# A change to a kernel

A Trainium2 kernel in raw Bass. Each change is traced through the code before it is run; then its result is given, and at the end why.

## The inputs

From the reference program:

~~~python
D_MODEL = 2048
BATCH = 1
SEQ = 256
DEPTH = 1
HEAD_DIM = 128
MOBA_HEADS = D_MODEL // (2 * HEAD_DIM)
MOBA_BLOCK = 256
MOBA_TOPK = 3
MOBA_Q_CHUNK = 64
DIFF_HEADS = D_MODEL // (4 * HEAD_DIM)
DIFF_V_DIM = 2 * HEAD_DIM
DIFF_Q_BLOCK = 128
ROT_DIM = HEAD_DIM // 4
ROPE_THETA = 500000.0
D_FF = 4 * D_MODEL
PLE_DIM = 256
NORM_EPS = 1e-6
MOBA_WIDTH = MOBA_HEADS * HEAD_DIM
DIFF_QK_WIDTH = DIFF_HEADS * 2 * HEAD_DIM
DIFF_V_WIDTH = DIFF_HEADS * DIFF_V_DIM
IN_WIDTH = 3 * MOBA_WIDTH + 2 * DIFF_QK_WIDTH + DIFF_V_WIDTH + 2 * D_MODEL
F32 = jnp.float32
D_MIX = D_MODEL
MLSTM_HEADS = 4
MLSTM_HEAD_DIM = (D_MIX // 2) // MLSTM_HEADS
MLSTM_WIDTH = MLSTM_HEADS * MLSTM_HEAD_DIM
MLSTM_CHUNK = 64
FOX_HEADS = 8
FOX_HEAD_DIM = (D_MIX - MLSTM_WIDTH) // FOX_HEADS
FOX_WIDTH = FOX_HEADS * FOX_HEAD_DIM
FOX_BLOCK = 128
D_FF_2 = ((8 * D_MODEL // 3 + 255) // 256) * 256
CONV_WIDTH = 3
EPS = 1e-6
IN_TOTAL = sum(IN_SIZES)
_drawn_inputs = setup_inputs
def setup_inputs(seed=0):
    out = dict(first_inputs(seed))
    for name, value in second_inputs(seed + 1).items():
        if name != "x":
            out[name + "_2"] = value
    return out
def setup_inputs(seed=0):
    import zlib
    import numpy as np
    out = dict(_drawn_inputs(seed))
    spreads = {}
    factors = {'diff_subln_g': 3.875,
     'g_mix_post': 4.005,
     'g_mlp_pre': 4.309,
     'g_mlp_post': 5.126,
     'g_ple_pre': 8.0,
     'g_ple_post': 5.414,
     'mix_norm_g_2': 6.448,
     'mlstm_out_g_2': 47.173,
     'fox_q_g_2': 8.0,
     'fox_k_g_2': 8.0,
     'ffn_norm_g_2': 6.694,
     'conv_b_2': 8.0,
     'ple_norm_g_2': 64.0,
     'p_2': 2.802,
     'w_ple_gate_2': 4.215,
     'w_ple_proj_2': 2.804}
    for name, (base, spread) in spreads.items():
        noise = np.random.default_rng([zlib.crc32(name.encode()), seed]).standard_normal(out[name].shape)
        drawn = base * np.exp(spread * noise) if base else spread * noise
        out[name] = __import__('jax').numpy.asarray(drawn.astype(out[name].dtype))
    for name, factor in factors.items():
        out[name] = (out[name] * factor).astype(out[name].dtype)
    return out
~~~

## The kernel

This version passes the check below. Parts that the changes do not touch are left out, as marked.

~~~python
from contextlib import ExitStack
import numpy as np
import concourse.bass as bass
from concourse import mybir
F32 = mybir.dt.float32
F32R = mybir.dt.float32r
ALU = mybir.AluOpType
ACT = mybir.ActivationFunctionType
P = 128
TOK = 256
DM = 2048
KT = DM // P
COL = 256
WIDE = 512
RING = 4
HALF = 4
LEAD = 3
# ... lines 18 to 24 left out
CONST_COLS = {}
def constants():
    parts, at = [], 0
# ... lines 28 to 64 left out
class At:
    def __init__(self, name, i=0, per_g=0, per_u=0, g=0, u=0, outer_turn=0, outer_units=0, outer_cross=0):
        self.g, self.u = G0[name] + g, U0[name] + u
        self.turn = i * (per_g // RING) + outer_turn
        self.units = i * per_u + outer_units
        self.cross = self.u - WIDE0[name]
        self.cross_units = i * per_u + outer_cross
    def halves(self, m):
        return 2 * self.g + m + 2 * RING * self.turn
    def unit(self, u):
        return self.u + u + self.units
    def crossed(self, u):
        return self.cross + u + self.cross_units
# ... lines 78 to 86 left out
    first, outer = chain.n, chain.dyn
# ... lines 88 to 109 left out
def two_blocks(nc, a, out):
# ... lines 111 to 118 left out
    X1 = sb("X1", [P, KT, 2, TOK], F32R)
    X2 = sb("X2", [P, KT, 2, TOK], F32R)
    G = sb("G", [P, KT, TOK])
    E = sb("E", [P, KT, TOK])
# ... lines 123 to 129 left out
    gain_rows = sb("gain_rows", [P, 2, WIDE])
# ... lines 131 to 140 left out
    G_tok, E_tok = (b[:, :, :].rearrange("p k t -> p (k t)").rearrange("p (q d) -> p q d", q=2) for b in (G, E))
    t_tok = t[:, :, :, :].rearrange("p a b c -> p (a b c)").rearrange("p (q c) -> p q c", q=2)
# ... lines 143 to 151 left out
    G_MAX, G_FLOOR, G_DECAY = G[:, 0:4, :], G[:, 4:8, :], G[:, 8:16, :]
    def const(name, rows=P):
        lo, hi = CONST_COLS[name]
        return con[0:rows, lo:hi]
    ident, mask, mask_t, tri = (const(n) for n in ("ident", "mask", "mask_t", "tri_ones"))
# ... lines 157 to 160 left out
    pw = ctx.enter_context(nc.psum_tensor("pw", [P, 4, 512], F32))
# ... lines 162 to 168 left out
    def vec(name, k):
        c = col[name]
        return cols[:, bass.ds(c + k, 1)]
# ... lines 172 to 177 left out
    gain_row_landed, gain_used = [sem(f"gain_row_landed{k}") for k in range(2)], sem("gain_used")
# ... lines 179 to 181 left out
    hi_done, lo_done, half_used = sem("hi_done"), sem("lo_done"), sem("half_used")
    cross_done, evac_done = sem("cross_done"), sem("evac_done")
    x_turned, eps_ready, zeros_ready = sem("x_turned"), sem("eps_ready"), sem("zeros_ready")
# ... lines 185 to 187 left out
    tile_made, tile_summed, tile_sums, tile_root, tile_norm, tile_h = (
        sem(n) for n in ("tile_made", "tile_summed", "tile_sums", "tile_root", "tile_norm", "tile_h"))
    h_ready = sem("h_ready")
    x1_hi, x1_ready = sem("x1_hi"), sem("x1_ready")
# ... lines 192 to 195 left out
    sig_done, gated, ple_gated, out_ready = (sem(n) for n in ("sig_done", "gated", "ple_gated", "out_ready"))
# ... lines 197 to 207 left out
    def plan(units):
        rows = []
        for u, (form, op, k0, counts) in enumerate(units):
            for q, n in enumerate(counts):
                rows.append((u, form, op, k0 + sum(counts[:q]), n, q == 0, q == len(counts) - 1))
        return rows
    full1 = ("features", X1, 0, (4, 4, 4, 4))
    tokens1 = ("tokens", X1, 0, (4, 4, 4, 4))
    wide1, wide2 = ("wide", X1, 0, 8 * (2,)), ("wide", X2, 0, 8 * (2,))
    MIX = plan([full1, full1, tokens1, full1])
# ... lines 218 to 231 stand in the diff
    @block.sync
    def _(sp):
        def load(at, g, source):
            k = at.g + g
            if not (isinstance(at.turn, int) and k + RING * at.turn < RING):
                sp.wait_ge(lo_done, at.halves(2 * g) - 2 * RING + 2)
            tiles = source.shape[0] // P
            dst = raw[:, k % RING, :, :].rearrange("p k c -> p (k c)")[:, 0:tiles * source.shape[1]]
            sp.dma_start(dst.rearrange("p (k c) -> p k c", k=tiles),
                         source.rearrange("(k p) c -> p k c", p=P)).then_inc(raw_landed[k % RING], 16)
        def wide(at, g, w, col0, row0=0, rows=2048):
            for q in range(rows // 512):
                load(at, g + q, w[bass.ds(row0 + q * 512, 512), bass.ds(col0, WIDE)])
        def unit(at, g, w, col0, row0=0, rows=2048):
            step = rows // 2 if rows >= 1536 else rows
            for q in range(rows // step):
                load(at, g + q, w[bass.ds(row0 + q * step, step), bass.ds(col0, COL)])
# ... lines 249 to 288 left out
        def square(name, w):
            def body(i):
                s = At(name, i, 8, 2)
                for u in range(2):
                    wide(s, 4 * u, w, i * (2 * WIDE) + u * WIDE)
            loop(sp, Chain(None), 2, 0, body)
# ... lines 295 to 299 left out
        def ffn1(b):
            def up(i):
                s = At("ffn1", i, 4, 2, outer_turn=b * 8, outer_units=b * 12, outer_cross=b * 8)
                for u in range(2):
                    unit(s, 2 * u, a["w_up"][0], b * 2048 + i * 512 + u * COL)
            def down(i):
                s = At("ffn1", i, 8, 2, g=16, u=8, outer_turn=b * 8, outer_units=b * 12, outer_cross=b * 8)
                for u in range(2):
                    wide(s, 4 * u, a["w_down"][0], i * (2 * WIDE) + u * WIDE, row0=b * 2048)
# ... lines 309 to 315 stand in the diff
            for u, c in enumerate((0, 1024, 2048, 3072)):
                unit(s, 2 * u, w_in2, c + i * COL)
        loop(sp, Chain(None), 4, 0, mlstm)
        def fox(i):
            s = At("fox", i, 12, 6)
            for q in range(2):
                for u, c in enumerate((4104, 5128, 6152)):
                    unit(s, 6 * q + 2 * u, w_in2, c + q * COL + i * (2 * COL))
        loop(sp, Chain(None), 2, 0, fox)
        square("out2", a["w_out_2"][0])
# ... lines 326 to 345 left out
        def leave(ready, q, c0, c1):
            sp.wait_ge(out_ready, ready)
# ... lines 348 to 354 left out
    def _(pool):
        steps = Chain(pool_steps)
        def gain_row(j, gain):
            pool.dma_start(gain_rows[:, j % 2, :], a[gain][0][(j % 4) * WIDE:(j % 4) * WIDE + WIDE].partition_broadcast(P)).then_inc(gain_row_landed[j % 2], 16)
# ... lines 359 to 375 left out
        for j in range(6, 12):
            pool.wait_ge(gain_used, j - 5)
            gain_row(j, "g_mlp_post" if j < 8 else "g_ple_post")
        for u in range(4):
            pool.wait_ge(evac_done, U0["proj2"] + u + 1)
            pool.dma_start(ple_kept[:, u * WIDE:u * WIDE + WIDE].rearrange("(q p) c -> p q c", p=P), E_tok[:, :, u * WIDE:u * WIDE + WIDE]).then_inc(ple_left, 16)
# ... lines 382 to 398 left out
    def _(act):
        steps = Chain(act_steps)
        A = nc.scalar.activation
        def hi(at, m):
            k = 2 * at.g + m + LEAD
            if isinstance(at.turn, int) and k + 8 * at.turn in (0, 2):
                act.wait_ge(first_half_landed[k // 2], 16)
            else:
                act.wait_ge(raw_landed[(k // 2) % RING], 16 * (k // 2 // RING + 1) + 16 * at.turn)
            if not (isinstance(at.turn, int) and k + 8 * at.turn < RING):
                act.wait_ge(half_used, k - RING + 1 + 8 * at.turn)
            A(split[:, k % RING, :, 0, :], raw[:, (k // 2) % RING, HALF * (k % 2):HALF * (k % 2) + HALF, :], ACT.Copy).then_inc(hi_done, 1)
        def evac(at, m, u):
# ... lines 412 to 432 stand in the diff
        def row(r, bank, dst):
            act.wait_ge(row_done, r)
            A(dst, pw[:, bank, 0:TOK], ACT.Copy).then_inc(row_ready, 1)
        def square(k, c, tokens, tiles=(0, 1)):
            for q in tiles:
                if squared(k) or c or q:
                    act.wait_ge(squares, squared(k) + 2 * c + q)
                A(junk[:, :], tokens(q), ACT.Square, accum_out=norm_sq[:, k, q, c:c + 1]).then_inc(squares, 1)
        def square_h(k, c):
            square(k, c, lambda q: h[:, q, columns(c)])
        def gained_hi(e, c, gain):
            for pair in range(2):
                act.wait_ge(x_turned, turned(e) + 2 * c + pair + 1)
                for k in range(2):
                    kt = 4 * c + 2 * pair + k
                    ins = A(X1[:, kt, 0, :], pw[:, 2 * (c % 2) + pair, k * TOK:k * TOK + TOK], ACT.Copy, scale=vec(gain, kt))
                ins.then_inc(x1_hi, 1)
# ... lines 450 to 452 left out
        for c in range(4):
            act.wait_ge(x_landed[c], 16)
            for kt in range(4 * c, 4 * c + 4):
                ins = A(X1[:, kt, 0, :], G[:, kt, :], ACT.Copy, scale=vec("g_mix_pre", kt))
                if kt % 2:
                    ins.then_inc(x1_hi, 1)
            if c < LEAD:
                hi(At("moba"), c - LEAD)
        def set_up_steps(m):
# ... lines 462 to 464 left out
            if m == 5:
                act.wait_ge(sums_done, 1)
                A(rn[:, 0, :], pw[:, 0, 0:TOK], ACT.Sqrt, bias=eps_col, scale=1.0 / DM).then_inc(root_done, 1)
# ... lines 468 to 477 left out
        def copy_pt(k, heads):
            for hh in range(heads):
                act.wait_ge(probs_turned, k + hh + 1)
                A(PT[:, hh, :], pw[:, hh, 0:384], ACT.Copy).then_inc(pt_ready, 1)
        def o_heads(k, tile):
            for hh in range(2):
                act.wait_ge(pv_done, k + hh + 1)
                A(X2[:, bass.ds(tile + hh, 1), 0, :], pw[:, 2 + hh, 0:TOK].unsqueeze(1), ACT.Copy).then_inc(o_hi, 1)
# ... lines 486 to 488 left out
        def o_norm(n):
            act.wait_ge(o_sums, n + 1)
            A(rn[:, 0, :], pw[:, 1, 0:TOK], ACT.Sqrt, bias=eps_col, scale=1.0 / 256).then_inc(o_root, 1)
# ... lines 492 to 552 left out
        def plain(name, rows, g=0, u=0, per=(4, 2), **outer):
# ... lines 554 to 572 left out
        def proj_unit(at, u, g0):
            if u % 2 == 0:
                act.wait_ge(pair_used, g0 + u // 2 + 1)
            else:
                act.wait_ge(half_used, at.halves(u) + 1)
            act.wait_ge(evac_done, at.unit(u))
            s = (at.u + u) % 2
            A(E_tok[:, :, columns(u)], ps[:, 2 * s:2 * s + 2, :], ACT.Copy).then_inc(evac_done, 1)
# ... lines 581 to 592 left out
        def ffn1(b):
            first = isinstance(b, int) and b == 0
            outer = dict(outer_turn=b * 8, outer_units=b * 12, outer_cross=b * 8)
            def up(i):
                s = At("ffn1", i, 4, 2, **outer)
                def after(m):
# ... lines 599 to 611 left out
                    if m in ((6, 7) if first and isinstance(i, int) else (3, 7)):
# ... lines 613 to 615 left out
                        A(X2[:, bass.ds(4 * i + 2 * u, 2), 0, :], t[:, (s.u + u) % 2], ACT.Copy).then_inc(hid_hi, 1)
                each_half(s, TWO, after)
            def last_down(i):
                s = At("ffn1", i, 8, 2, g=16, u=8, **outer)
                def after(m):
                    if m % 8 == 7:
                        n = 2 * i + m // 8
                        act.wait_ge(evac_done, s.unit(m // 8) + 1)
                        square(3, n, lambda q: G_tok[:, q, columns(n)])
                each_half(s, DOWN, after)
            def end_by_tiles(s):
                last = lambda q: G_tok[:, q, columns(3)]
                for m in range(13):
                    hi(s, m)
                    if m == 7:
                        act.wait_ge(evac_done, s.unit(0) + 1)
                        square(3, 2, lambda q: G_tok[:, q, columns(2)])
                act.wait_ge(tile_summed, 1)
                square(3, 3, last, (0,))
                act.wait_ge(tile_sums, 1)
# ... lines 636 to 646 stand in the diff
                up(0)
            loop(act, steps, 4, 0, up, start=int(first))
            if isinstance(b, int) and b == 3:
                last_down(0)
                end_by_tiles(At("ffn1", 1, 8, 2, g=16, u=8, **outer))
            else:
                loop(act, steps, 2, 0, plain("ffn1", DOWN, 16, 8, (8, 2), **outer))
        ffn1(0)
        act.wait_ge(gate_w_landed, 96)
        A(gate_split[:, :, 0, :], gate_w[:, :, :], ACT.Copy).then_inc(gate_split_hi, 1)
        loop(act, steps, 3, 0, ffn1, start=1)
        ffn1(3)
        def gate_unit(at, m, u, n, free, tokens_used):
            act.wait_ge(half_used, at.halves(m) + 1)
            act.wait_ge(evac_done, at.unit(u))
            if tokens_used:
                act.wait_ge(free, tokens_used)
            s = (at.u + u) % 2
            k = 4 if free is ple_gated else 8
            for q in range(2):
                ins = A(t_tok[:, q, :], ps[:, 2 * s + q, :], ACT.Sigmoid, scale=norm_col[:, k, q:q + 1])
                if q == 0 and free is out_ready:
                    ins.then_inc(sig_done, 1)
            return ins
        def gate1(i):
# ... lines 672 to 703 stand in the diff
        s = At("proj2")
        proj_unit(s, 0, 2)
        proj_unit(s, 1, 2)
        hi(s, 1)
        gained_hi(4, 0, "mix_norm_g_2")
        proj_unit(s, 2, 2)
        hi(s, 2)
        proj_unit(s, 3, 2)
        gained_hi(4, 1, "mix_norm_g_2")
# ... lines 713 to 743 left out
        def mlstm(i):
            s = At("mlstm", i, 8, 4)
            first = isinstance(i, int)
            def after(m):
# ... lines 748 to 761 left out
                if m == 15:
                    act.wait_ge(evac_done, s.unit(3) + 1)
# ... lines 764 to 871 left out
        def last_gate(s):
            bank = 2 * ((s.u + 1) % 2)
            act.wait_ge(evac_done, s.unit(1))
            act.wait_ge(out_ready, 6)
            act.wait_ge(tile_made, 2)
            A(t_tok[:, 0, :], ps[:, bank, :], ACT.Sigmoid, scale=norm_col[:, 8, 0:1]).then_inc(sig_done, 1)
            act.wait_ge(half_used, s.halves(15) + 1)
            A(t_tok[:, 1, 0:TOK], ps[:, bank + 1, 0:TOK], ACT.Sigmoid, scale=norm_col[:, 8, 1:2]).then_inc(sig_done, 1)
            A(t_tok[:, 1, TOK:512], ps[:, bank + 1, TOK:512], ACT.Sigmoid, scale=norm_col[:, 8, 1:2]).then_inc(sig_done, 1)
        def gate2(i):
            s = At("gate2", i, 8, 2)
            def after(m):
# ... lines 884 to 890 left out
                if m % 8 == 7:
# ... lines 892 to 896 left out
                    else:
                        gate_unit(s, m, m // 8, n, out_ready, 2 * n).then_inc(evac_done, 1)
# ... lines 899 to 902 left out
    def _(dve):
        steps = Chain(dve_steps)
        TT, STT = nc.vector.tensor_tensor, nc.vector.scalar_tensor_tensor
        def settled():
            dve.wait_ge(dve_steps, steps.done())
        def lo(at, m):
            k = 2 * at.g + m + LEAD
            dve.wait_ge(hi_done, k + 1 + 8 * at.turn)
            TT(split[:, k % RING, :, 1, :], raw[:, (k // 2) % RING, HALF * (k % 2):HALF * (k % 2) + HALF, :],
               split[:, k % RING, :, 0, :], ALU.subtract).then_inc(lo_done, 1)
# ... lines 913 to 916 left out
        def evac_normed(at, u, dst, norm=rn[:, 1, :]):
# ... lines 918 to 927 left out
            steps.step(nc.vector.tensor_scalar(dst[:, 0, :], dst[:, 0, :], norm_col[:, k, 0:1], None, ALU.mult))
            nc.vector.tensor_scalar(dst[:, 1, :], dst[:, 1, :], norm_col[:, k, 1:2], None, ALU.mult).then_inc(evac_done, 1)
        def evac_values(at, u, k):
# ... lines 931 to 947 stand in the diff
            s = (at.u + u) % 2
# ... lines 949 to 957 stand in the diff
            dve.wait_ge(squares, squared(k) + 8)
            nc.vector.tensor_reduce(norm_ms[:, k, :], norm_sq[:, k, :, :], mybir.AxisListType.X, ALU.add).then_inc(sums_done, 1)
# ... lines 960 to 963 left out
        def norm_diagonal(k):
            for q in range(2):
                ins = nc.vector.tensor_scalar(diag[:, q, :], ident, norm_col[:, k, q:q + 1], None, ALU.mult)
            ins.then_inc(diag_ready, 1)
        def add_normed(k, c, src):
            for q in range(2):
                ins = STT(h[:, q, columns(c)], src(q), norm_col[:, k, q:q + 1], h[:, q, columns(c)], ALU.mult, ALU.add)
            ins.then_inc(h_ready, 1)
        def add_normed_tile(c, q, done):
            STT(h[:, q, columns(c)], G_tok[:, q, columns(c)], norm_col[:, 3, q:q + 1], h[:, q, columns(c)], ALU.mult, ALU.add).then_inc(done, 1)
        def of_G(c):
            return lambda q: G_tok[:, q, columns(c)]
        def of_t(q):
# ... lines 977 to 980 left out
        def apply_gain(k, n, dst):
            row = gain_row(2 * k - 2 + n)
            dve.wait_ge(squares, squared(k) + 2 * n + 2)
            TT(dst, G_tok[:, :, columns(n)], row, ALU.mult).then_inc(gain_used, 1)
# ... lines 985 to 987 left out
        for c in range(4):
            for kt in range(4 * c, 4 * c + 4):
                if kt % 2 == 0:
                    dve.wait_ge(x1_hi, kt // 2 + 1)
                ins = STT(X1[:, kt, 1, :], G[:, kt, :], vec("g_mix_pre", kt), X1[:, kt, 0, :], ALU.mult, ALU.subtract)
                if kt % 2:
                    ins.then_inc(x1_ready, 1)
# ... lines 995 to 1141 left out
        def branch(i):
            s = At("branch", i, 8, 6)
            def after(m):
# ... lines 1145 to 1150 left out
                pair = bass.ds(4 * i + 2 * n, 2)
# ... lines 1152 to 1207 left out
        def ffn1(b):
            first = isinstance(b, int) and b == 0
            last = isinstance(b, int) and b == 3
            outer = dict(outer_turn=b * 8, outer_units=b * 12, outer_cross=b * 8)
            def up(i):
                s = At("ffn1", i, 4, 2, **outer)
                def after(m):
# ... lines 1215 to 1223 left out
                    if m in ((6, 7) if first and isinstance(i, int) else (3, 7)):
# ... lines 1225 to 1229 left out
                        STT(tile, tile, 0.0, tile, ALU.max, ALU.mult).then_inc(hid_done, 1)
                        dve.wait_ge(hid_hi, k + 1)
                        TT(X2[:, bass.ds(4 * i + 2 * u, 2), 1, :], tile, X2[:, bass.ds(4 * i + 2 * u, 2), 0, :], ALU.subtract).then_inc(hid_ready, 1)
                each_half(s, TWO, after)
            def down(i):
                s = At("ffn1", i, 8, 2, g=16, u=8, **outer)
                def after(m):
# ... lines 1237 to 1239 left out
                    if m % 8 == 7:
# ... lines 1241 to 1244 left out
                        else:
                            dve.wait_ge(evac_done, s.unit(u))
                            TT(dst, dst, wide_sums(s, m, u), ALU.add).then_inc(evac_done, 1)
                each_half(s, DOWN, after)
            def end_by_tiles(s):
                bank = 2 * ((s.u + 1) % 2)
                cs = columns(3)
                for m in range(13):
# ... lines 1253 to 1256 left out
                    if m == 7:
                        dve.wait_ge(evac_done, s.unit(0))
                        TT(G_tok[:, :, columns(2)], G_tok[:, :, columns(2)], wide_sums(s, m, 0), ALU.add).then_inc(evac_done, 1)
                dve.wait_ge(evac_done, s.unit(1))
                dve.wait_ge(tile_made, 1)
                TT(G_tok[:, 0, cs], G_tok[:, 0, cs], ps[:, bank, :], ALU.add).then_inc(tile_summed, 1)
                dve.wait_ge(gain_row_landed[1], 16 * 4)
                dve.wait_ge(tile_summed, 1)
                steps.step(TT(t_tok[:, 0, :], G_tok[:, 0, cs], gain_rows[:, 1, :], ALU.mult))
                dve.wait_ge(squares, squared(3) + 7)
                nc.vector.tensor_reduce(norm_ms[:, 3, 0:1], norm_sq[:, 3, 0:1, :], mybir.AxisListType.X, ALU.add).then_inc(tile_sums, 1)
                dve.wait_ge(tile_root, 1)
                nc.vector.reciprocal(norm_col[:, 3, 0:1], norm_root[:, 3, 0:1]).then_inc(tile_norm, 1)
# ... lines 1270 to 1291 stand in the diff
            if last:
                down(0)
                end_by_tiles(At("ffn1", 1, 8, 2, g=16, u=8, **outer))
# ... lines 1295 to 1298 left out
        TT(gate_split[:, :, 1, :], gate_w[:, :, :], gate_split[:, :, 0, :], ALU.subtract).then_inc(gate_split_lo, 1)
        loop(dve, steps, 3, 8, ffn1, start=1)
        ffn1(3)
# ... lines 1302 to 1331 stand in the diff
        norm_sum(5)
        dve.wait_ge(ple_gated, 4)
        apply_gain(5, 3, t_tok)
        norm_inverse(5)
        dve.wait_ge(gain_used, 8)
        s = At("proj2")
        add_normed(5, 0, of_G(0))
        add_normed(5, 1, of_G(1))
        gained_lo(4, 0, "mix_norm_g_2")
# ... lines 1341 to 1347 left out
        def gate_steps(m):
# ... lines 1349 to 1354 left out
            if m == 5:
# ... lines 1356 to 1363 left out
                STT(GR[0:16, 3], GR[0:16, 1], 0.0, GR[0:16, 2], ALU.min, ALU.subtract).then_inc(gates, 1)
                for pad in pads:
                    steps.step(nc.vector.memset(pad[:, 0:P], 0.0))
            if m == 8:
                dve.wait_ge(gates, 12)
                TT(GR[0:4, 0], pw[0:4, 3, 0:TOK], GR[0:4, 4], ALU.subtract).then_inc(gates, 1)
# ... lines 1370 to 1377 left out
        def weights_argument(i):
# ... lines 1379 to 1383 left out
            TT(PR[:, 0, TOK:384], mask_t[:, TOK:384], row1, ALU.subtract).then_inc(wt_arg, 1)
# ... lines 1385 to 1432 left out
        def fox(i):
            s = At("fox", i, 12, 6)
            def norm_heads(q, b):
# ... lines 1436 to 1438 left out
                for tile in range(2 * b, 2 * b + 2):
                    for hh in range(2):
                        n = 2 * tile + hh
                        cs = slice(hh * P, hh * P + P)
# ... lines 1443 to 1447 left out
            def decay(q):
                for hh in range(2):
                    rows = G_DECAY[:, 2 * q + hh, :]
# ... lines 1451 to 1490 left out
        def add_h(at, m, u, n):
            cs = columns(n)
# ... lines 1493 to 1567 left out
        def gated_tile(sig, q, c0, c1):
            dve.wait_ge(sig_done, sig + 1)
            cs = slice(1536 + c0, 1536 + c1)
            steps.step(TT(t_tok[:, q, c0:c1], E_tok[:, q, cs], t_tok[:, q, c0:c1], ALU.mult))
            settled()
            TT(h[:, q, cs], h[:, q, cs], t_tok[:, q, c0:c1], ALU.add).then_inc(out_ready, 1)
        def gate2(i):
            s = At("gate2", i, 8, 2)
            def after(m):
# ... lines 1577 to 1588 left out
                elif m % 8 == 7:
                    n = 2 * i + m // 8
                    for q in range(2):
# ... lines 1592 to 1597 left out
                        TT(h[:, q, columns(n)], h[:, q, columns(n)], t_tok[:, q, :], ALU.add).then_inc(out_ready, 1)
# ... lines 1599 to 1602 left out
    def _(pe):
        MM, T = nc.tensor.matmul, nc.tensor.transpose
# ... lines 1605 to 1608 left out
        def blocks(at, m, u, form, op, b0, tiles, first, last, tokens=(0, 1)):
            slot = (2 * at.g + m) % RING
            s = (at.u + u) % 2
            for n, kt in enumerate(tiles):
                start, stop = first and n == 0, last and n == len(tiles) - 1
                if form == "wide":
                    ins = wide_tile(s, op[:, kt], split[:, slot, 2 * (b0 + n):2 * (b0 + n) + 2], start, stop, tokens)
                    continue
                w = split[:, slot, b0 + n]
                stay, move = (w, op[:, kt]) if form == "features" else (op[:, kt], w)
                for j in range(2):
                    MM(ps[:, 2 * s + j, :], stay[:, 0, j * P:j * P + P], move, start=start, stop=False, skip_group_check=True)
                for j in range(2):
                    ins = MM(ps[:, 2 * s + j, 0:TOK], stay[:, 1, j * P:j * P + P], move[:, 0, :], start=False, stop=stop, skip_group_check=True)
            return ins
        def wide_tile(s, x, w, start, stop, tokens):
            for q in tokens:
                dst = ps[:, 2 * s + q, :].rearrange("p (a c) -> p a c", a=2)
                x_hi, x_lo = (x[:, part, q * P:q * P + P] for part in range(2))
                MM(dst, x_hi, w[:, :, 0, :], start=start, stop=False, skip_group_check=True)
# ... lines 1629 to 1635 stand in the diff
                if first:
                    unit_start(at, u)
# ... lines 1638 to 1645 stand in the diff
                    if first and q == 0:
                        unit_start(at, u)
# ... lines 1648 to 1671 stand in the diff
                    for q in range(2):
                        ins = T(pw[:, 2 * (c % 2) + pair, k * TOK + q * P:k * TOK + q * P + P], h[:, q, kt * P:kt * P + P], ident)
                ins.then_inc(x_turned, 1)
        def turn_normed(e, b, c):
            pe.wait_ge(h_ready, 4 * b + c + 1)
            turn(e, c)
# ... lines 1678 to 1711 left out
        def weigh_heads(at, u, k):
            pe.wait_ge(evac_done, at.unit(u) + 1)
# ... lines 1714 to 1720 left out
        def sum_o(n):
            pe.wait_ge(o_squares, n + 1)
            MM(pw[:, 1, 0:TOK], ones, MX[:, 2, :], start=True, stop=False)
            MM(pw[:, 1, 0:TOK], ones, MX[:, 3, :], start=False, stop=True).then_inc(o_sums, 1)
        def moba(i):
            s = At("moba", i, 8, 4)
            def before(m):
# ... lines 1728 to 1738 left out
            each_half(s, MIX, x1_is(0), before)
        moba(0)
        loop(pe, Chain(None), 4, 0, moba, start=1)
        def diff(i):
            s = At("diff", i, 8, 4)
            def before(m):
                if m == 12:
# ... lines 1746 to 1760 stand in the diff
            if m == 2:
                sum_o(3)
            if m == 7:
# ... lines 1764 to 1772 left out
        def out1(i):
            s = At("out1", i, 8, 2)
            def before(m):
# ... lines 1776 to 1780 left out
        def proj_unit(at, u, op, tile):
# ... lines 1782 to 1785 left out
            first = blocks(at, 2 * g, u, "wide", op, u % 2, (tile,), True, False)
            last = blocks(at, 2 * g + 1, u, "wide", op, u % 2, (tile + 1,), False, True)
            if u % 2 == 0:
                last.then_inc(pair_used, 1)
            else:
                first.then_inc(half_used, 1)
                last.then_inc(half_used, 1)
# ... lines 1793 to 1800 left out
        def ffn1(b):
# ... lines 1802 to 1808 left out
            def hidden(m, u, upto):
                if u == 0:
                    pe.wait_ge(hid_ready, b * 8 + upto // 2)
            if first:
                each_half(At("ffn1"), TWO, x1_is(2), start_up)
            loop(pe, Chain(None), 4, 0, lambda i: each_half(At("ffn1", i, 4, 2, **outer), TWO, x1_is(2)), start=int(first))
            if isinstance(b, int) and b == 3:
# ... lines 1816 to 1850 stand in the diff
        proj_unit(s, 0, X2, 12)
        proj_unit(s, 1, X2, 12)
        proj_unit(s, 2, X2, 12)
        turn_normed(4, 2, 0)
        proj_unit(s, 3, X2, 12)
        turn_normed(4, 2, 1)
        def gate_steps(m):
            if m in (1, 2):
                turn_normed(4, 2, m + 1)
# ... lines 1860 to 1872 left out
            if m == 9:
# ... lines 1874 to 1876 left out
                MM(pw[0:4, 3, 0:TOK], ident[0:16, 12:16], GR[0:16, 1], start=True, stop=True).then_inc(gates, 1)
# ... lines 1878 to 1884 left out
        def mlstm(i):
            s = At("mlstm", i, 8, 4)
            first = isinstance(i, int)
            def before(m):
# ... lines 1889 to 1892 left out
                if m == (13 if first else 9):
                    pe.wait_ge(evac_done, s.unit(1) + 1)
# ... lines 1895 to 1899 left out
                if m == (15 if first else 13):
                    pe.wait_ge(pt_gated, i + 1)
                    pe.wait_ge(evac_done, s.unit(2) + 1)
# ... lines 1903 to 1907 left out
        def fox(i):
# ... lines 1909 to 1916 left out
            def before(m):
# ... lines 1918 to 1945 left out
        def out2(i):
            s = At("out2", i, 8, 2)
            def before(m):
# ... lines 1949 to 1978 left out
        def last_turns(m):
            if m > 5 and m % 6 == 2:
                u = m // 6 - 1
                pe.wait_ge(evac_done, U0["ffn2b"] + 12 + u + 1)
                turn(6, u)
# ... lines 1984 to 1991 left out
        at = At("gate2", 1, 8, 2)
# ... lines 1993 to 2009 left out
~~~

## The check

Each version is built for the chip and then run in the instruction-level simulator with its race detector on. The run must end, and the outputs must be finite and agree with the reference within bounds. A version can fail by a data race, a semaphore race, a deadlock, NaN or inf, wrong values, a read of memory that it has not written, or a refusal by the build. The simulator fills memory that was never written with NaN and refuses most reads of bytes that still belong to an earlier tile.

## Change 1, to the kernel above

~~~diff
--- before.py
+++ after.py
@@ -218,14 +218,18 @@
     BRANCH = plan(2 * [full1, ("features", X2, 0, (4, 4)), ("features", X2, 8, (4, 4))])
     TWO = plan([full1, full1])
     OUT1 = GATE = plan([wide1, wide1])
+    GATE_BY_ROWS = [(m // 2 % 2, "wide", X1, 4 * (m // 4) + 2 * (m % 2), 2, m in (0, 2), m in (13, 15)) for m in range(16)]
     OUT2 = DOWN = plan([wide2, wide2])
     DOWN3 = plan(4 * [("wide", X2, 0, 6 * (2,))])
     FOX = plan(2 * [tokens1, tokens1, tokens1])
     def columns(n):
         return slice(n * WIDE, n * WIDE + WIDE) if isinstance(n, int) else bass.ds(n * WIDE, WIDE)
+    SHIFT = {e: 2 * (e > 2) for e in range(7)}
     def turned(e):
-        return 8 * (e - 2)
-    TURNED3 = 8
+        return 8 * (e - 2) + SHIFT[e]
+    def made(e):
+        return 8 * e + SHIFT[e]
+    TURNED3, MADE3 = 8, 24
     def squared(k):
         return 8 * (k - 1)
     block = ctx.enter_context(nc.Block())
@@ -309,7 +313,12 @@
             loop(sp, Chain(None), 4, 0, up)
             loop(sp, Chain(None), 2, 0, down)
         loop(sp, Chain(None), 4, 0, ffn1)
-        square("gate1", a["w_ple_gate"][0])
+        w = a["w_ple_gate"][0]
+        for c in range(4):
+            for u in range(2):
+                load(At("gate1"), 2 * c + u, w[c * 512:c * 512 + 512, u * WIDE:u * WIDE + WIDE])
+        for u in range(2):
+            wide(At("gate1", 1, 8, 2), 4 * u, w, (2 + u) * WIDE)
         proj("proj2", a["w_ple_proj_2"][0])
         def mlstm(i):
             s = At("mlstm", i, 8, 4)
@@ -412,21 +421,21 @@
             s = (at.u + u) % 2
             act.wait_ge(half_used, at.halves(m) + 1)
             A(cross[:, s], ps[:, 2 * s:2 * s + 2, TOK:512], ACT.Copy).then_inc(cross_done, 1)
-        def each_half(at, rows, after, final=False, split_made=None):
+        def each_half(at, rows, after, final=False, split_made=None, begun=0):
             for m, (u, form, _, _, _, _, last) in enumerate(rows):
-                if not (final and m + LEAD >= len(rows)):
+                if m >= begun and not (final and m + LEAD >= len(rows)):
                     hi(at, m)
                 if split_made:
                     split_made(m)
                 if last and form != "wide":
                     evac(at, m, u)
                 after(m)
-        def gained_hi_tile(c, q):
-            act.wait_ge(x_turned, TURNED3 + 2 * q + c + 1)
-            for k in range(4):
-                kt = 4 * c + k
-                ins = A(X1[:, kt, 0, q * P:q * P + P], pw[:, 2 * c + q, k * P:k * P + P], ACT.Copy, scale=vec("g_ple_pre", kt))
-            ins.then_inc(x1_hi, 1)
+        def gained_hi_tile(q):
+            for pair in range(2):
+                act.wait_ge(x_turned, TURNED3 + 2 * q + pair + 1)
+                for kt in (2 * pair, 2 * pair + 1):
+                    ins = A(X1[:, kt, 0, q * P:q * P + P], pw[:, 2 * q + pair, kt % 2 * P:kt % 2 * P + P], ACT.Copy, scale=vec("g_ple_pre", kt))
+                ins.then_inc(x1_hi, 1)
         def root(k):
             act.wait_ge(sums_done, k + 1)
             A(norm_root[:, k, :], norm_ms[:, k, :], ACT.Sqrt, bias=eps_col, scale=1.0 / DM).then_inc(root_done, 1)
@@ -636,11 +645,11 @@
                 A(norm_root[:, 3, 0:1], norm_ms[:, 3, 0:1], ACT.Sqrt, bias=eps_col, scale=1.0 / DM).then_inc(tile_root, 1)
                 hi(s, 13)
                 hi(s, 14)
-                gained_hi_tile(0, 0)
+                gained_hi_tile(0)
                 hi(s, 15)
                 act.wait_ge(evac_done, s.unit(1) + 1)
                 square(3, 3, last, (1,))
-                gained_hi_tile(1, 0)
+                hi(At("gate1"), 0)
                 act.wait_ge(sums_done, 4)
                 A(norm_root[:, 3, 1:2], norm_ms[:, 3, 1:2], ACT.Sqrt, bias=eps_col, scale=1.0 / DM).then_inc(root_done, 1)
             if first:
@@ -672,32 +681,31 @@
             s = At("gate1", i, 8, 2)
             def after(m):
                 if i == 0 and m == 0:
-                    gained_hi_tile(0, 1)
-                    gained_hi_tile(1, 1)
+                    gained_hi_tile(1)
                 if i == 0 and m == 1:
-                    gained_hi(3, 2, "g_ple_pre")
+                    gained_hi(3, 1, "g_ple_pre")
                 if i == 0 and m == 2:
                     square_h(4, 0)
                     square_h(4, 1)
-                if i == 0 and m == 3:
-                    gained_hi(3, 3, "g_ple_pre")
-                    square_h(4, 2)
-                if i == 0 and m == 4:
-                    square_h(4, 3)
-                if i == 0 and m == 5:
+                if i == 0 and m in (5, 8):
+                    c = 2 + m // 8
+                    gained_hi(3, c, "g_ple_pre")
+                    square_h(4, c)
+                if i == 0 and m == 10:
                     root(4)
-                if m % 8 == 7:
-                    n = 2 * i + m // 8
+                if m in ((13, 15) if i == 0 else (7, 15)):
+                    u = m // (15 if i == 0 else 8)
+                    n = 2 * i + u
                     if n == 0:
                         act.wait_ge(norm_done, 5)
-                    gate_unit(s, m, m // 8, n, ple_gated, n).then_inc(evac_done, 1)
+                    gate_unit(s, m, u, n, ple_gated, n).then_inc(evac_done, 1)
                     if n == 3:
                         hi(At("proj2"), 0)
                     act.wait_ge(ple_gated, n + 1)
                     square(5, n, lambda q: G_tok[:, q, columns(n)])
                 if i == 1 and m == 2:
                     embed(1, X2[:, 12:14])
-            each_half(s, GATE, after)
+            each_half(s, GATE if i else GATE_BY_ROWS, after, begun=1 - i)
         gate1(0)
         gate1(1)
         root(5)
@@ -931,17 +939,16 @@
             evac_tokens(at, u, k, V)
         def gained_lo(e, c, gain):
             for pair in range(2):
-                dve.wait_ge(x1_hi, 8 * e + 2 * c + pair + 1)
+                dve.wait_ge(x1_hi, made(e) + 2 * c + pair + 1)
                 for k in range(2):
                     kt = 4 * c + 2 * pair + k
                     ins = STT(X1[:, kt, 1, :], pw[:, 2 * (c % 2) + pair, k * TOK:k * TOK + TOK], vec(gain, kt), X1[:, kt, 0, :], ALU.mult, ALU.subtract)
                 ins.then_inc(x1_ready, 1)
-        def gained_lo_tile(c, q):
-            dve.wait_ge(x1_hi, 8 * 3 + 2 * q + c + 1)
-            for k in range(4):
-                kt = 4 * c + k
-                ts = slice(q * P, q * P + P)
-                ins = STT(X1[:, kt, 1, ts], pw[:, 2 * c + q, k * P:k * P + P], vec("g_ple_pre", kt), X1[:, kt, 0, ts], ALU.mult, ALU.subtract)
+        def gained_lo_pair(q, pair):
+            dve.wait_ge(x1_hi, MADE3 + 2 * q + pair + 1)
+            ts = slice(q * P, q * P + P)
+            for kt in (2 * pair, 2 * pair + 1):
+                ins = STT(X1[:, kt, 1, ts], pw[:, 2 * q + pair, kt % 2 * P:kt % 2 * P + P], vec("g_ple_pre", kt), X1[:, kt, 0, ts], ALU.mult, ALU.subtract)
             ins.then_inc(x1_ready, 1)
         def wide_sums(at, m, u):
             dve.wait_ge(half_used, at.halves(m) + 1)
@@ -949,9 +956,9 @@
             return ps[:, 2 * s:2 * s + 2, :]
         def evaced(at, u):
             dve.wait_ge(evac_done, at.unit(u) + 1)
-        def each_half(at, rows, after, final=False):
+        def each_half(at, rows, after, final=False, begun=0):
             for m in range(len(rows)):
-                if not (final and m + LEAD >= len(rows)):
+                if m >= begun and not (final and m + LEAD >= len(rows)):
                     lo(at, m)
                 after(m)
         def norm_sum(k):
@@ -1270,22 +1277,23 @@
                 dve.wait_ge(tile_norm, 1)
                 add_normed_tile(0, 0, tile_h)
                 lo(s, 13)
-                add_normed_tile(1, 0, tile_h)
-                gained_lo_tile(0, 0)
+                lo(s, 14)
+                gained_lo_pair(0, 0)
                 dve.wait_ge(half_used, s.halves(15) + 1)
                 TT(G_tok[:, 1, cs], G_tok[:, 1, cs], ps[:, bank + 1, :], ALU.add).then_inc(evac_done, 1)
-                lo(s, 14)
+                gained_lo_pair(0, 1)
                 lo(s, 15)
-                gained_lo_tile(1, 0)
                 dve.wait_ge(squares, squared(3) + 8)
                 nc.vector.tensor_reduce(norm_ms[:, 3, 1:2], norm_sq[:, 3, 1:2, :], mybir.AxisListType.X, ALU.add).then_inc(sums_done, 1)
-                dve.wait_ge(evac_done, s.unit(1) + 1)
-                TT(t_tok[:, 1, :], G_tok[:, 1, cs], gain_rows[:, 1, :], ALU.mult).then_inc(gain_used, 1)
+                lo(At("gate1"), 0)
                 dve.wait_ge(root_done, 4)
                 nc.vector.reciprocal(norm_col[:, 3, 1:2], norm_root[:, 3, 1:2]).then_inc(norm_done, 1)
                 dve.wait_ge(norm_done, 4)
                 add_normed_tile(0, 1, h_ready)
-                add_normed_tile(1, 1, h_ready)
+                gained_lo_pair(1, 0)
+                gained_lo_pair(1, 1)
+                dve.wait_ge(evac_done, s.unit(1) + 1)
+                TT(t_tok[:, 1, :], G_tok[:, 1, cs], gain_rows[:, 1, :], ALU.mult).then_inc(gain_used, 1)
             if first:
                 up(0)
             loop(dve, steps, 4, 2, up, start=int(first))
@@ -1302,30 +1310,27 @@
         def gate1(i):
             s = At("gate1", i, 8, 2)
             def after(m):
-                if i == 0 and m == 0:
-                    gained_lo_tile(0, 1)
-                    gained_lo_tile(1, 1)
-                    add_normed(3, 2, of_G(2))
-                if i == 0 and m == 1:
-                    gained_lo(3, 2, "g_ple_pre")
-                    dve.wait_ge(gain_used, 4)
-                    add_normed(3, 3, of_t)
-                if i == 0 and m == 3:
-                    gained_lo(3, 3, "g_ple_pre")
-                if i == 0 and m == 5:
+                if i == 0 and m < 3:
+                    if m == 2:
+                        dve.wait_ge(gain_used, 4)
+                    add_normed(3, m + 1, of_t if m == 2 else of_G(m + 1))
+                if i == 0 and m in (1, 5, 8):
+                    gained_lo(3, {1: 1, 5: 2, 8: 3}[m], "g_ple_pre")
+                if i == 0 and m == 10:
                     norm_sum(4)
-                if i == 0 and m == 6:
+                if i == 0 and m == 11:
                     norm_inverse(4)
                 if i == 1 and m == 2:
                     embed(1, X2[:, 12:14])
-                if m % 8 == 1 and (i or m > 7):
-                    n = 2 * i + m // 8 - 1
+                if i == 1 and m in (1, 3, 9):
+                    n = {1: 0, 3: 1, 9: 2}[m]
                     apply_gain(5, n, G_tok[:, :, columns(n)])
-                if m % 8 == 7:
-                    n = 2 * i + m // 8
-                    dve.wait_ge(evac_done, s.unit(m // 8) + 1)
+                if m in ((13, 15) if i == 0 else (7, 15)):
+                    u = m // (15 if i == 0 else 8)
+                    n = 2 * i + u
+                    dve.wait_ge(evac_done, s.unit(u) + 1)
                     TT(G_tok[:, :, columns(n)], E_tok[:, :, columns(n)], t_tok, ALU.mult).then_inc(ple_gated, 1)
-            each_half(s, GATE, after)
+            each_half(s, GATE if i else GATE_BY_ROWS, after, begun=1 - i)
         gate1(0)
         gate1(1)
         lo(At("proj2"), 0)
@@ -1629,7 +1634,7 @@
                 MM(dst, x_hi, w[:, :, 1, :], start=False, stop=False, skip_group_check=True)
                 ins = MM(dst, x_lo, w[:, :, 0, :], start=False, stop=stop, skip_group_check=True)
             return ins
-        def each_half(at, rows, ready=None, before=None, start=0):
+        def each_half(at, rows, ready=None, before=None, start=0, amid=None):
             for m, (u, form, op, k0, per, first, last) in list(enumerate(rows))[start:]:
                 if before:
                     before(m)
@@ -1638,8 +1643,13 @@
                 if ready:
                     ready(m, u, k0 + per)
                 pe.wait_ge(lo_done, at.halves(m) + 1)
-                blocks(at, m, u, form, op, 0, range(k0, k0 + per), first, last).then_inc(half_used, 1)
-        def by_tiles(at, rows, m0, before):
+                if amid and m >= 14:
+                    blocks(at, m, u, form, op, 0, range(k0, k0 + 2), first, False)
+                    amid(m)
+                    blocks(at, m, u, form, op, 2, range(k0 + 2, k0 + per), False, last).then_inc(half_used, 1)
+                else:
+                    blocks(at, m, u, form, op, 0, range(k0, k0 + per), first, last).then_inc(half_used, 1)
+        def by_tiles(at, rows, m0, before, amid=None):
             for q in range(2):
                 for m in range(m0, m0 + 4):
                     u, form, op, k0, per, first, last = rows[m]
@@ -1648,24 +1658,27 @@
                     before(m - m0, q)
                     if q == 0:
                         pe.wait_ge(lo_done, at.halves(m) + 1)
-                    ins = blocks(at, m, u, form, op, 0, range(k0, k0 + per), first, last, (q,))
+                    blocks(at, m, u, form, op, 0, (k0,), first, False, (q,))
+                    if amid:
+                        amid(m - m0, q)
+                    ins = blocks(at, m, u, form, op, 1, (k0 + 1,), False, last, (q,))
                     if q == 1:
                         ins.then_inc(half_used, 1)
                     elif m0 and m == m0 + 3:
                         ins.then_inc(tile_made, 1)
-        def turn_tile(c, q):
-            for k in range(4):
-                kt = 4 * c + k
-                ins = T(pw[:, 2 * c + q, k * P:k * P + P], h[:, q, kt * P:kt * P + P], ident)
-            ins.then_inc(x_turned, 1)
+        def turn_tile(q):
+            for pair in range(2):
+                for kt in (2 * pair, 2 * pair + 1):
+                    ins = T(pw[:, 2 * q + pair, kt % 2 * P:kt % 2 * P + P], h[:, q, kt * P:kt * P + P], ident)
+                ins.then_inc(x_turned, 1)
         def x1_is(e):
             def ready(m, u, upto):
                 if u == 0:
-                    pe.wait_ge(x1_ready, 8 * e + upto // 2)
+                    pe.wait_ge(x1_ready, made(e) + upto // 2)
             return ready
         def turn(e, c):
             if c >= 2:
-                pe.wait_ge(x1_ready, 8 * e + 2 * c - 2)
+                pe.wait_ge(x1_ready, made(e) + 2 * c - 2)
             for pair in range(2):
                 for k in range(2):
                     kt = 4 * c + 2 * pair + k
@@ -1746,15 +1759,16 @@
                     pe.wait_ge(rope_done, i + 5)
                     pe.wait_ge(o_ready, 8 + i)
                     score(2 * i + 8)
+                if m == 2 and not isinstance(i, int):
+                    sum_o(i - 1)
+            def amid(m):
                 if m == 14:
                     turn_probs(8 + i, 1)
                 if m == 15:
                     pe.wait_ge(evac_done, s.unit(2) + 1)
                     pe.wait_ge(pt_ready, 8 + i + 1)
                     weigh_tiles()
-                if m == 2 and not isinstance(i, int):
-                    sum_o(i - 1)
-            each_half(s, MIX, None, before)
+            each_half(s, MIX, None, before, amid=amid)
         diff(0)
         loop(pe, Chain(None), 4, 0, diff, start=1)
         def finish_diff(m):
@@ -1816,35 +1830,30 @@
                 each_half(At("ffn1", 0, 8, 2, g=16, u=8, **outer), DOWN, hidden)
                 at = At("ffn1", 1, 8, 2, g=16, u=8, **outer)
                 each_half(at, DOWN[:12], hidden)
-                by_tiles(at, DOWN, 12, first_turn)
+                by_tiles(at, DOWN, 12, lambda m, q: None, first_turn)
             else:
                 loop(pe, Chain(None), 2, 0, lambda i: each_half(At("ffn1", i, 8, 2, g=16, u=8, **outer), DOWN, hidden))
         def first_turn(m, q):
-            if (m, q) == (3, 1):
+            if (m, q) == (2, 1):
                 pe.wait_ge(tile_h, 1)
-                turn_tile(0, 0)
+                turn_tile(0)
         ffn1(0)
         loop(pe, Chain(None), 3, 0, ffn1, start=1)
         ffn1(3)
-        pe.wait_ge(tile_h, 2)
-        turn_tile(1, 0)
-        def gate1_turns(m, q):
+        def gate1_before(m, q):
+            if (m, q) == (2, 1):
+                turn_normed(3, 1, 1)
+            pe.wait_ge(x1_ready, MADE3 + 2 * q + m % 2 + 1)
+        def gate1_amid(m, q):
             if (m, q) == (3, 0):
                 pe.wait_ge(h_ready, 5)
-                turn_tile(0, 1)
-            if (m, q) == (0, 1):
-                pe.wait_ge(h_ready, 6)
-                turn_tile(1, 1)
-            if m % 2 == 0:
-                pe.wait_ge(x1_ready, 8 * 3 + 2 * q + m // 2 + 1)
-            if (m, q) == (2, 1):
-                turn_normed(3, 1, 2)
-        def last_turn(m):
-            if m == 4:
-                turn_normed(3, 1, 3)
+                turn_tile(1)
+        def last_turns(m):
+            if m in (5, 8):
+                turn_normed(3, 1, 2 + m // 8)
         at = At("gate1")
-        by_tiles(at, GATE, 0, gate1_turns)
-        each_half(at, GATE, x1_is(3), last_turn, start=4)
+        by_tiles(at, GATE_BY_ROWS, 0, gate1_before, gate1_amid)
+        each_half(at, GATE_BY_ROWS, x1_is(3), last_turns, start=4)
         each_half(At("gate1", 1, 8, 2), GATE, x1_is(3), lambda m: embed(1) if m == 2 else None)
         s = At("proj2")
         pe.wait_ge(p_ready, 2)
~~~

### Trace

1. The hunks in order.
- Plan: adds `GATE_BY_ROWS`, `SHIFT`, `made`, `MADE3 = 24`; `turned(e)` grows by 2 for e > 2.
- SP: gate1's first eight loads are ordered by row chunk c, then column unit u.
- ACT: `begun`; `gained_hi_tile(q)` now covers kt 0..3 with two `x1_hi` increments; the end of `ffn1(3)` adds `hi(gate1, 0)`; gate1 `after` is remapped.
- DVE: `made(e)` waits, `gained_lo_pair`, reordered tail, gate1 `after`.
- PE: `amid` in `each_half` and `by_tiles`, `turn_tile(q)`, `made(e)` in `x1_is` and `turn`, diff's turns moved into `amid`, gate1's turns moved.

2. GATE_BY_ROWS. m=0: u0, k0 0, first. m=1: u0, k0 2. m=2: u1, k0 0, first. m=3: u1, k0 2. m=4,5: u0, k0 4,6. m=12: u0, k0 12; m=13: u0, k0 14, last. m=15: u1, k0 14, last. SP's load 2c+u holds rows c*512, four k-tiles of 512 columns; halves 2(2c+u) and +1 carry k-tiles 4c..4c+1 and 4c+2..4c+3. Half m=5 is load 2, c=1, u=0, k-tiles 6,7. This agrees. The second trip uses `At("gate1", 1, 8, 2)` with columns (2+u)*WIDE: turn 2, g 0 to 7, as before.

3. `x_turned` counts. Old: the gate's tile turns gave four increments (two c, two q) and c=2,3 gave two each: 8. New: `turn_tile(0)` 2, `turn_tile(1)` 2, `turn(3,1)`, `turn(3,2)`, `turn(3,3)` 2 each: 10. `turned(3)` = 8+2 = 10. `gained_hi(3,1)` waits 10+2+pair+1 = 13, 14. Base is 8 and the tiles bring 12, so turn(3,1) brings 13, 14. c=2: 15, 16; c=3: 17, 18. `turned(4)` = 16+2 = 18, so 19 is its first. `TURNED3 + 2q + pair + 1` gives 9..12. All agree; later events shift uniformly through `turned`.

4. `x1_hi` and `x1_ready`. MADE3 = 24; tiles bring 25..28; `made(3)` = 26; `gained_lo(3,1)` waits 29, 30. After c=3 the count is 34 = `made(4)`. The PE wait `x1_is(3)` for upto=6 is 26+3 = 29, the first pair of c=1. In `turn(3,2)` the wait is 26+2 = 28: all c=0 work is done, freeing banks 0..3. `turn(3,3)` waits 26+4 = 30: c=1 done.

5. Banks of pw. `turn_tile(q)` writes banks 2q and 2q+1, first 256 columns. `turn(3,1)` writes banks 2 and 3, with no `x1_ready` wait since c<2. Those banks held tile 1's turned values, which ACT and DVE read. Is it guarded? The call sits in `gate1_before` at (2,1), and the preceding `gate1_before` calls (0,1),(1,1) waited for `x1_ready` 24+2+0+1 = 27 and 28. Both pairs of tile 1 have been read by DVE then, and each DVE read waits for ACT's `x1_hi`. Closed. Banks 0,1 in `turn_tile(0)` follow earlier use that the prior code also guarded by the wait on `tile_h`. Banks 2,3 for `turn_tile(1)` were last touched by phase 2's c=3 turns, long consumed by ffn1. `turn(3,2)` reuses banks 0,1, read by tile 0's pairs, count 26. Closed.

6. PE order against DVE at the end of ffn1(3). by_tiles m0=12: q=0 for m 12..15, `tile_made` at m=15 with q 0. DVE's loop did lo for m up to 12, that is halves up to 15. At (2,1), q=1, PE waits `tile_h` 1, which now follows the single `add_normed_tile(0,0)`. DVE reaches it without q=1 results: `tile_sums`, `tile_root`, `tile_norm` come from q=0. Then `lo(s,13)` needs a free split slot; k = 13+LEAD = half 16, slot shared with half 12. ACT's `hi(s,13)` waits `half_used` for half 12, incremented at (0,1), before `turn_tile` at (2,1). `hi(s,14)` waits half 13, at (1,1), also before. `gained_hi_tile(0)` then waits 9, 10 from (2,1). `hi(s,15)` waits half 14, which follows the turn at (2,1). DVE: lo 13, lo 14, gained pair 0, wait half 15, evac, pair 1, lo 15. ACT's evac wait comes after hi 15. No circle.

7. ACT `hi(gate1, 0)`: half 3 of gate1, needs `half_used` of half 15 of ffn1 (slot (3) reuse), given at the end. Preceding waits: evac_done from DVE, satisfied. DVE's `lo(gate1,0)` follows. ACT: `squares` increment to squared+8 happens before `hi(gate1,0)`; DVE waits it before. Good. `root_done` 4 follows `sums_done` 4, issued before `lo(gate1,0)`. Good. With `begun=1`, both skip m=0. The DVE `add_normed_tile(0,1,h_ready)` makes `h_ready` 5; then gained_lo_pair(1,0) waits x1_hi 27.

8. Does that DVE wait deadlock? PE gate1: (0,0) waits `x1_ready` 25, `lo_done` half 0 (made by lo(s,13)); (1,0) 26; (2,0) 25; (3,0) 26 and lo half 3, then the first block, then `h_ready` 5 and `turn_tile(1)`. ACT gate1 `after(0)` runs `gained_hi_tile(1)` with no `hi` in front. DVE passes to pairs 27, 28, and only then forms t_tok tile 1, whose `evac_done` is satisfied. PE at (0,1) waits 27. Closed.

9. PE (2,1) calls `turn_normed(3,1,1)`: `pe.wait_ge(h_ready, 4*1+1+1)` = 6. DVE gives 5 in ffn1, then gate1 m=0 is `add_normed(3,1)` giving 6, without `lo` before it. m=1: lo(1) is half 4, needing ACT's hi(1), which waits half 0 used at (0,1). Good. DVE add c=2 gives 7, then `gained_lo(3,1)` waits x1_hi 29; ACT at m=1 does `hi(1)` then `gained_hi(3,1)` needing 13, after (2,1). `hi(1)` needs half 0 only. DVE m=2: `lo(2)`, `gain_used` 4, adds c=3, `h_ready` 8.
ACT m=2: `hi(2)`, squares of h 0 and 1.

10. Middle trips. PE m=4 needs `x1_ready` 29 and lo half 4 (both produced by m=1). m=5: `turn_normed(3,1,2)` waits `h_ready` 7 and `x1_ready` 28, then waits x1 30. Producers for c=2 sit at after(5), behind lo(5), half 8, slot 0, which needs half 4 used: done before the turn. `hi(3)`, `hi(4)` need halves 2,3. PE m=8 needs k 8,9: 31, produced at after(5). But before(8) runs `turn_normed(3,1,3)` first, wait x1 30 and `h_ready` 8. Banks 2,3 are read by c=1, complete. c=3's producers at after(8) follow `hi(8)`, which needs half 7 used: PE gave it before m=8. Halves 9,10,11 use c=2 counts up to 32. Half 12 needs 33, from after(8), and lo half 12 from lo(9). Closed.

11. Squares: `square_h(4,c)` at ACT m=2 for c=0,1, does h lie settled? x_turned 13,14 at m=1 implies PE waited `h_ready` 6, covering columns 0 and 1. For c=2,3 `gained_hi` at 5 and 8 implies 7 and 8. `root(4)` at 10 waits `sums_done` 5; DVE `norm_sum(4)` at 10 waits squares up to 8 more: all issued. `norm_inverse` at 11.

12. Gate evacuations. m=13: `gate_unit(s,13,0,0)` waits half 13 used, the last half of unit 0; m=15 for unit 1. Both engines have n=0 at 13, n=1 at 15. ACT's m=13 issue comes after `hi(13)`, needing half 12 used. PE needs `lo` only through half 15, made by m=12. Gate unit 1 waits `ple_gated` 1, DVE m=13. t_tok tile 1 is last read by DVE `add_normed(3,3)`, before `x_turned` 17. Unit 0 writes t after that. `int(13/15)`: `13 // 15` = 0, `15 // 15` = 1; for i=1, 7//8=0, 15//8=1. `unit_start(at, 1)` runs at m=2 (by_tiles q=0), waiting on accumulators used two units back, that is ffn1's last unit, evac'd by DVE before `gained_lo_pair(0,1)`. PE (2,0) waits that before any (·,1); DVE's evac needs only ffn half 15. Unit 0's accumulators: `s.unit(0)` evac, earlier. Wide zero region: q=0 and q=1 are different banks 2s+q, so `start` in each is proper. For m=2,3 unit 1 uses the other s.

13. `apply_gain(5,n)` in trip 1 at m 1, 3, 9. n=0 waits squares +2, n=1 waits +4, ACT's square for n=1 is at trip 0's m=15, before its trip-1 work. n=2 at 9 follows trip-1 m=7. Gain rows: `gain_row(j)` pool refills wait `gain_used` j-5; row index j=8 needs `gain_used` 3, rows 6 and 7 belong to g_mlp_post. `gain_used` 4 now comes after the pairs, and is still before the gate uses. The t_tok multiply reads gain_rows[1] before `gain_used` 4 releases it. `add_normed(3,3,of_t)` reads t_tok after the wait for 4, and tile 0's `steps.step` write is earlier in the same queue.

14. Diff: does moving turns midway inside half 14/15 open anything? The probability turns write pw, while blocks write ps; m=15's amid waits `evac_done` unit(2)+1 and `pt_ready`. Unit 2's last half is m=11, and its evac precedes. Is ACT's `copy_pt` placed at after(13)? It needs `probs_turned`, now issued after half 14's first two k-tiles and before half 14 completes: no need of half 15. ACT could reach it only through `hi(13)`, which needs half 12. MIX m=15 has u=3, `per` 4, so range(k0, k0+2) and b0=2 indexes 2,3 of split. Good. Form "features"; accumulate flags False, last. Start flag on m 14 is False.

15. SP's loads: `load` waits `lo_done` halves(2g)-8+2, order unchanged. Slice widths equal WIDE, `wide` for trip 1 is the same as the `square` body, and turn is an integer. Static turn use of `k + RING * turn < RING` is false as G0 is large.

16. Tail race check: `add_normed_tile(0,1,h_ready)` writes h tile 1 columns 0..511; PE's `turn_tile(0)` reads tile 0, and `turn_tile(1)` waits 5. `add_normed(3,1)` writes columns 512..1023 of both tiles, reading norm_col[3] q=0,1; the explicit `norm_done` 4 wait covers it. X1 columns: gained c=0 tile 0 writes kt 0..3 while ffn1(3)'s down reads X2, so X1 is free. Removed `tile_h` 2 has no remaining waiter in the printed code.

17. The riskiest access is `turn(3,1)` overwriting pw banks 2 and 3 with no wait of its own; it is closed by `pe.wait_ge(x1_ready, MADE3 + 2 * q + m % 2 + 1)` at (1,1), value 28. The counts agree throughout, and the forecast is a pass, with the omitted helper lines as remaining doubt.

Verdict before the run: it passes the check (chance of passing: 77 in 100).

### Result

The version passed the check.

## Why change 1 passed

A near version failed with a data race:

~~~text
PsumBankConflict: PSUM bank conflict (core 0): Activation READ(pw) and the earlier PE WRITE(pw) both use PSUM bank 4, partitions 0-31, and nothing orders them: the earlier instruction is PE instruction #7241 and engine Activation is only synchronized with PE instructions through #7239.
Prior Instruction I-12033 :  PE Matmult out=[dt.float32@pw_set+384:[[2048, 128], [1, 128]]] in=[dt.float32@con_set:[[1664, 128], [1, 128]], dt.float32@h_set+384:[[4096, 128], [1, 128]]] start_tensor_calc=True stop_tensor_calc=True is_transpose=True tile_size=(128, 128) tile_position=(0, 0)  update:S[x_turned]++1
[cut]
~~~

From that version to this one:

~~~diff
--- before.py
+++ after.py
@@ -435,5 +435,5 @@
                 act.wait_ge(x_turned, TURNED3 + 2 * q + pair + 1)
                 for kt in (2 * pair, 2 * pair + 1):
-                    ins = A(X1[:, kt, 0, q * P:q * P + P], pw[:, q, kt * P:kt * P + P], ACT.Copy, scale=vec("g_ple_pre", kt))
+                    ins = A(X1[:, kt, 0, q * P:q * P + P], pw[:, 2 * q + pair, kt % 2 * P:kt % 2 * P + P], ACT.Copy, scale=vec("g_ple_pre", kt))
                 ins.then_inc(x1_hi, 1)
         def root(k):
@@ -949,5 +949,5 @@
             ts = slice(q * P, q * P + P)
             for kt in (2 * pair, 2 * pair + 1):
-                ins = STT(X1[:, kt, 1, ts], pw[:, q, kt * P:kt * P + P], vec("g_ple_pre", kt), X1[:, kt, 0, ts], ALU.mult, ALU.subtract)
+                ins = STT(X1[:, kt, 1, ts], pw[:, 2 * q + pair, kt % 2 * P:kt % 2 * P + P], vec("g_ple_pre", kt), X1[:, kt, 0, ts], ALU.mult, ALU.subtract)
             ins.then_inc(x1_ready, 1)
         def wide_sums(at, m, u):
@@ -1670,5 +1670,5 @@
             for pair in range(2):
                 for kt in (2 * pair, 2 * pair + 1):
-                    ins = T(pw[:, q, kt * P:kt * P + P], h[:, q, kt * P:kt * P + P], ident)
+                    ins = T(pw[:, 2 * q + pair, kt % 2 * P:kt % 2 * P + P], h[:, q, kt * P:kt * P + P], ident)
                 ins.then_inc(x_turned, 1)
         def x1_is(e):
~~~

The change lets ACT start on a first-tile pair after two transposes, while PE is still transposing the next pair. `turn_tile(q)` increments `x_turned` after kt 0 and 1, then writes kt 2 and 3. What keeps this right is the destination `pw[:, 2 * q + pair, kt % 2 * P:kt % 2 * P + P]`: pair 0 goes to bank 2q and pair 1 to bank 2q+1 of `pw`. `gained_hi_tile` and `gained_lo_pair` read the same places.

The near version put all four transposes of a tile in `pw[:, q, kt * P:kt * P + P]`, one bank. Its message names PE #7241, writing at `pw_set+384` from `h_set+384`: q=0, kt=3, in PSUM bank 4. ACT was synchronized only through #7239, which by count is kt=1, the end of pair 0. The reader is therefore likely the pair 0 copy waiting for `TURNED3 + 1` = 9. Disjoint columns do not help. The deciding rule is in the message and in the PSUM page: two engines on one bank and quadrant must be ordered, whatever the address.

The split also separates DVE's read of pair 0 from ACT's read of pair 1. Within one pair `x1_hi` orders the two readers. That read-read case was not run.

On a chip. No chip run of this version is shown, and a pass in the simulator leaves that open.

The trace in hindsight. The forecast was right, but the trace never tested the decisive overlap. Step 5 notes that "`turn_tile(q)` writes banks 2q and 2q+1" and goes on to later reuse. It does not ask whether ACT may read pair 0 while PE writes pair 1. Step 17 chose `turn(3,1)` over banks 2 and 3; its closure at 28 is sound, but it is not what the near run broke.

In the old code `turn_tile(0, 0)` behind `tile_h` wrote only bank 0 (`2 * c + q`), and bank 1 was first written by `turn_tile(0, 1)` after the `h_ready` 5 wait. The new code writes bank 1 earlier, right behind the wait on `tile_h`. Recounted: `x_turned` 9 to 18, `x1_hi` 25 to 34, and the reuse waits 28 and 30.

Step 5's "last touched by phase 2's c=3 turns", step 12 on `unit_start` and step 14 on `copy_pt` rest on left-out lines. The pass settles them for the simulator only.

To carry over. When a semaphore increment is moved to the middle of a group of PSUM writes so that another engine can start early, check that the writes after the increment go to a different bank (or at least a different quadrant) from the one being read, not merely to different columns, or that they wait for the read.
